# A change to a kernel

A Trainium2 kernel in Tile for eight cores. Each change is traced through the code before it is run; then its result is given, and at the end why.

## The inputs

From the reference program:

~~~python
D_MODEL = 2048
BATCH = 1
SEQ = 256
DEPTH = 1
CHUNK = 64
NORM_EPS = 1e-6
GDN_HEADS = 8
GDN_HEAD_DIM = 128
GDN_WIDTH = GDN_HEADS * GDN_HEAD_DIM
GDN_CONV = 4
ATT_HEADS = 8
ATT_HEAD_DIM = 128
ATT_WIDTH = ATT_HEADS * ATT_HEAD_DIM
ATT_LEFT_CHUNKS = 8
BAND = (ATT_LEFT_CHUNKS + 1) * CHUNK
REL_MAX = 256
REL_SIZE = REL_MAX + CHUNK
D_FF = 5504
IN_SPLIT = (GDN_WIDTH, GDN_WIDTH, GDN_WIDTH, GDN_WIDTH, GDN_HEADS, GDN_HEADS,
            ATT_WIDTH, ATT_WIDTH, ATT_WIDTH, D_MODEL, D_MODEL)
IN_WIDTH = sum(IN_SPLIT)
kernel_name = "hybrid_gdn_chunkattn_macaron_block"
_drawn_inputs = setup_float32
def setup_float32(seed: int = 0) -> dict:
    key = jax.random.key(0)
    ks = jax.random.split(key, 24)
    f32 = jnp.float32
    L = DEPTH
    nrm = lambda k, shape, fan_in: jax.random.normal(k, shape, f32) * (fan_in ** -0.5)
    gain = lambda k, shape: 1.0 + 0.02 * jax.random.normal(k, shape, f32)
    dt = jnp.exp(jax.random.uniform(ks[8], (L, GDN_HEADS), f32, math.log(1e-3), math.log(1e-1)))
    return {
        "x": jax.random.normal(ks[0], (BATCH, SEQ, D_MODEL), f32),
        "ffn1_norm": gain(ks[1], (L, D_MODEL)),
        "ffn1_w_gate": nrm(ks[2], (L, D_MODEL, D_FF), D_MODEL),
        "ffn1_w_up": nrm(ks[3], (L, D_MODEL, D_FF), D_MODEL),
        "ffn1_w_down": nrm(ks[4], (L, D_FF, D_MODEL), D_FF),
        "mix_norm": gain(ks[5], (L, D_MODEL)),
        "w_in": nrm(ks[6], (L, D_MODEL, IN_WIDTH), D_MODEL),
        "gdn_conv": nrm(ks[7], (L, GDN_CONV, 3 * GDN_WIDTH), GDN_CONV),
        "gdn_A_log": jnp.log(jax.random.uniform(ks[9], (L, GDN_HEADS), f32, 1.0, 16.0)),
        "gdn_dt_bias": dt + jnp.log(-jnp.expm1(-dt)),
        "gdn_out_norm": gain(ks[10], (L, GDN_HEAD_DIM)),
        "att_q_norm": gain(ks[11], (L, ATT_HEAD_DIM)),
        "att_k_norm": gain(ks[12], (L, ATT_HEAD_DIM)),
        "att_rel_bias": 0.1 * jax.random.normal(ks[13], (L, ATT_HEADS, REL_SIZE), f32),
        "w_branch_gdn": nrm(ks[14], (L, GDN_WIDTH, D_MODEL), GDN_WIDTH),
        "w_branch_att": nrm(ks[15], (L, ATT_WIDTH, D_MODEL), ATT_WIDTH),
        "w_out": nrm(ks[16], (L, D_MODEL, D_MODEL), D_MODEL),
        "ffn2_norm": gain(ks[17], (L, D_MODEL)),
        "ffn2_w_gate": nrm(ks[18], (L, D_MODEL, D_FF), D_MODEL),
        "ffn2_w_up": nrm(ks[19], (L, D_MODEL, D_FF), D_MODEL),
        "ffn2_w_down": nrm(ks[20], (L, D_FF, D_MODEL), D_FF),
    }
def setup_float32(seed=0):
    import zlib
    import numpy as np
    out = dict(_drawn_inputs(seed))
    spreads = {}
    factors = {'ffn1_norm': 5.903,
     'mix_norm': 5.132,
     'gdn_out_norm': 8.0,
     'att_q_norm': 8.0,
     'att_k_norm': 8.0,
     'att_rel_bias': 29.238,
     'ffn2_norm': 22.304}
    for name, (base, spread) in spreads.items():
        noise = np.random.default_rng([zlib.crc32(name.encode()), seed]).standard_normal(out[name].shape)
        drawn = base * np.exp(spread * noise) if base else spread * noise
        out[name] = __import__('jax').numpy.asarray(drawn.astype(out[name].dtype))
    for name, factor in factors.items():
        out[name] = (out[name] * factor).astype(out[name].dtype)
    return out
def setup_inputs():
    return {k: jnp.asarray(v).astype(jnp.bfloat16) for k, v in setup_float32(0).items()}
~~~

## The kernel

This version passes the check below. Parts that the changes do not touch are left out, as marked.

~~~python
import numpy as np
import concourse.bass as bass
from concourse import mybir
F32 = mybir.dt.float32
BF = mybir.dt.bfloat16
H16 = mybir.dt.float16
ACT = mybir.ActivationFunctionType
OP = mybir.AluOpType
AX = mybir.AxisListType
ALL = ("core_a", "core_b", "hbm")
T = 256
EPS = 1e-6
NF = 5
TAIL = 48
def input_shard_spec():
    col = (None, None, ALL)
    return {
        "ffn1_w_gate": col, "ffn1_w_up": col, "ffn1_w_down": col,
        "ffn2_w_gate": col, "ffn2_w_up": col, "ffn2_w_down": col,
        "w_branch_gdn": col, "w_branch_att": col, "w_out": col,
        "mix_norm": (None, ALL), "ffn2_norm": (None, ALL),
        "gdn_A_log": (None, ALL), "gdn_dt_bias": (None, ALL),
        "att_rel_bias": (None, ALL, None),
    }
def _tables():
    sel = np.zeros((8, 128, 2), np.float32)
    for p in range(8):
        for r in range(8):
            sel[p, r * 16 + p, 0] = 1
            sel[p, r * 16 + 8 + p, 1] = 1
    return sel
def kernel(tc, ins, outs):
    nc = tc.nc
    PE, DVE, SC, GP, SP = nc.tensor, nc.vector, nc.scalar, nc.gpsimd, nc.sync
    G = [list(range(8))]
# ... lines 36 to 40 left out
    with contextlib.ExitStack() as es:
        sb = es.enter_context(tc.sbuf_pool(name="sb", bufs=1))
        ps = es.enter_context(tc.psum_pool(name="ps", bufs=1))
        def S(shape, dt, name, tag=None, bufs=None):
            kw = {}
            if tag:
                kw["tag"] = tag
            if bufs:
                kw["bufs"] = bufs
            return sb.tile(shape, dt, name=name, **kw)
        cnt = [0]
        def acc():
            cnt[0] += 1
            return ps.tile([128, 2, T], F32, name=f"acc{cnt[0]}", tag="acc", bufs=4)
        def misc(shape=(128, 512), dt=F32):
            cnt[0] += 1
            return ps.tile(list(shape), dt, name=f"misc{cnt[0]}", tag="misc", bufs=3)
        def att(shape=(128, 512), dt=F32):
            cnt[0] += 1
            return ps.tile(list(shape), dt, name=f"att{cnt[0]}", tag="att", bufs=1)
        C = {"order": False}
        def pe(i):
            if C["order"]:
                dep(i, C.get("pe"), False)
                C["pe"] = i
            return i
        def mm(o, l, r, start, stop):
            return pe(PE.matmul(o, l, r, start=start, stop=stop))
        def mma(o, l, r, start, stop):
            return pe(PE.matmul(o, l, r, start=start, stop=stop, skip_group_check=True))
        def tr(o, i, ident):
            return pe(PE.transpose(o, i, ident))
        def dep(ins, on, sync=True):
            if on is not None:
                tc.add_manual_dep(ins.ins, on.ins.name, mybir.DependencyInfo(
                    mybir.DependencyClass.Sync if sync else mybir.DependencyClass.NoSync,
                    mybir.DependencyReason.DATA), reason="order")
        flight = []
        def load(dst, src, kb, on=None, window=2048, **kw):
            i = SP.dma_start(out=dst, in_=src, **kw)
            dep(i, on)
            tot = kb
            for j_, k_ in reversed(flight):
                if tot + k_ > window:
                    dep(i, j_)
                    break
                tot += k_
            flight.append((i, kb))
            return i
# ... lines 90 to 99 left out
        MC = [(0, 384), (384, 304)]
        def load_gu(pre, i, nm, on=None, split=4, window=2048):
            o, n = MC[i]
            w = S([128, 16, n], BF, f"{pre}{nm}{i}", tag=f"w{nm}{i}")
            k = 16 // split
            parts = []
            for q in range(split):
                parts.append(lambda q=q: load(w[:, q * k:(q + 1) * k, :], ins[f"{pre}_w_{nm}"][0, q * k * 128:(q + 1) * k * 128, o:o + n]
                                              .rearrange("(k p) c -> p k c", p=128), 4 * n // split, on, window))
            return w, parts
        def issue(parts):
            for f in parts:
                f()
        def load_d(pre, p, on=None, window=2048):
            v = ins[f"{pre}_w_down"][0].rearrange("(r f) c -> f r c", r=8)
            n = 128 if p < NF else TAIL
            w = S([n, 8, 256], BF, f"{pre}dn{p}", tag=f"wdn{p}")
            load(w[:], v[p * 128:p * 128 + n], 512, on, window)
            return w
        K = {}
        def consts():
            SP.dma_start(out=nrow[0:2, :], in_=ins["mix_norm"][0, :].rearrange("(k p) -> k p", p=128))
            SP.dma_start(out=nrow[2:4, :], in_=ins["ffn2_norm"][0, :].rearrange("(k p) -> k p", p=128))
            for i, n in enumerate(("att_q_norm", "att_k_norm", "gdn_out_norm")):
                SP.dma_start(out=nrow[4 + i:5 + i, :], in_=ins[n][0:1, :])
            xo = S([128, 2, 256], BF, "xo")
            SP.dma_start(out=xo[:], in_=ins["x"][0, :, bass.ds(pid * 256, 256)].rearrange("(t p) c -> p t c", p=128))
            sel = S([128, 2], F32, "sel")
            SP.dma_start(out=sel[:], in_=sel_d[bass.ds(pid * 128, 128), :])
            alog = S([128, 1], BF, "alog")
            SP.dma_start(out=alog[:], in_=bass.AP(ins["gdn_A_log"], 0, [[0, 128], [1, 1]]), allow_slow_non_contiguous=True)
            dtb = S([128, 1], BF, "dtb")
            SP.dma_start(out=dtb[:], in_=bass.AP(ins["gdn_dt_bias"], 0, [[0, 128], [1, 1]]), allow_slow_non_contiguous=True)
            cwr = S([12, 128], BF, "cwr")
            for i in range(3):
                SP.dma_start(out=cwr[i * 4:i * 4 + 4, :], in_=ins["gdn_conv"][0, :, bass.ds(pid * 128 + i * 1024, 128)])
            rel = ins["att_rel_bias"]
            Ha = S([128, 128], BF, "Ha")
            Hb = S([128, 128], BF, "Hb")
            GP.memset(Ha[:], -1e30)
            SP.dma_start(out=Ha[0:64, 64:128], in_=bass.AP(rel, 0, [[1, 64], [1, 64]]))
            SP.dma_start(out=Ha[64:128, :], in_=bass.AP(rel, 0, [[1, 64], [1, 128]]))
            SP.dma_start(out=Hb[:], in_=bass.AP(rel, 64, [[1, 128], [1, 128]]))
            wab = S([128, 2, 16], BF, "wab")
            SP.dma_start(out=wab[:], in_=ins["w_in"][0][bass.ds(pid * 256, 256), 4096:4112].rearrange("(k p) c -> p k c", p=128))
            K.update(xo=xo, sel=sel, alog=alog, dtb=dtb, cwr=cwr, Ha=Ha, Hb=Hb, wab=wab)
        wg1, wu1 = [], []
        for i in range(2):
            g_, gp_ = load_gu("ffn1", i, "gate", None, 4, 6144)
            u_, up_ = load_gu("ffn1", i, "up", None, 4, 6144)
            wg1.append(g_)
            wu1.append(u_)
            for x_, y_ in zip(gp_, up_):
                issue([x_, y_])
        consts()
        wd1 = [load_d("ffn1", p, None, 1536) for p in range(6)]
        win = ins["w_in"][0]
        segs = {"gq": 0, "gk": 1024, "gv": 2048, "gz": 3072, "aq": 4112, "ak": 5136, "av": 6160}
        wi = {}
        xo, sel, alog, dtb, cwr, Ha, Hb, wab = [K[n] for n in ("xo", "sel", "alog", "dtb", "cwr", "Ha", "Hb", "wab")]
        def load_seg(n, on=None, half=None):
            if n not in wi:
                wi[n] = S([128, 16, 128], BF, "wi_" + n, tag="wi_" + n)
            ks = slice(0, 16) if half is None else slice(half * 8, half * 8 + 8)
            load(wi[n][:, ks, :], win[ks.start * 128:ks.stop * 128, bass.ds(pid * 128 + segs[n], 128)]
                 .rearrange("(k p) c -> p k c", p=128), 1024 if half is None else 512, on)
        def load_gate(n, o, on=None):
            w = S([128, 16, 256], BF, "wi_" + n)
            load(w[:], win[:, bass.ds(pid * 256 + o, 256)].rearrange("(k p) c -> p k c", p=128), 1024, on)
            wi[n] = w
        wbr = {}
        def load_br(n, on=None):
            if not wbr:
                C["wbr"] = S([128, 2, 8, 256], BF, "wbr", tag="wx")
            w = C["wbr"][:, len(wbr)]
            load(w, ins["w_branch_" + n][0].rearrange("(h p) c -> p h c", p=128), 512, on)
            wbr[n] = w
# ... lines 177 to 192 left out
        onesb = S([128, 128], BF, "onesb")
        GP.memset(onesb[:], 1.0)
        onesf = S([128, 128], F32, "onesf")
# ... lines 196 to 198 left out
        LN = lambda o, i, scale=1.0: sact(out=o, in_=i, func=ACT.Ln, bias=epsc[:], scale=scale)
        def rs(o, i, scale, tmp):
            LN(tmp, i, scale)
            return sact(out=o, in_=tmp, func=ACT.Exp, scale=-0.5)
        def sigmoid(v, src):
            sact(out=v, in_=src, func=ACT.Exp, scale=-1.0)
            sact(out=v, in_=v, func=ACT.Ln, bias=onesf[:, 0:1])
            sact(out=v, in_=v, func=ACT.Exp, scale=-1.0)
        tab = {"pre": None}
        def table(name, after=None):
            i = SC.preload_act_table_set(name)
            dep(i, after, False)
            tab["pre"] = i
        def sact(**kw):
            i = SC.activation(**kw)
            dep(i, tab["pre"], False)
            return i
        tn = ["L128", "L64", "U64", "L32", "U32", "Ld", "Ud", "caus", "J"]
        masks = S([128, len(tn), 128], BF, "masks")
        M = {n: masks[:, i, :] for i, n in enumerate(tn)}
        def make_masks():
            def asel(v, pattern, op, base, cm):
                GP.affine_select(out=v, in_=v, pattern=pattern, compare_op=op, fill=0.0, base=base, channel_multiplier=cm)
# ... lines 222 to 249 left out
        DVE.tensor_copy(out=n1f[:], in_=pn[:])
        wt = S([128, 16, 112], BF, "wt")
        GP.memset(wt[:, :, 48:64], 0.0)
        hT = S([128, 16, T], BF, "hT", tag="big8a")
# ... lines 254 to 268 left out
        for t in range(2):
            dep(sact(out=junk[:], in_=xt[t], func=ACT.Square, accum_out=ssq0[:, t:t + 1]), lastev, False)
        def bcast_row(colap, dst):
            p = misc()
            for t in range(2):
                mm(p[:, t * 128:(t + 1) * 128], colap[:, t:t + 1].to_broadcast([128, 128]), idf, start=True, stop=True)
            DVE.tensor_copy(out=dst, in_=p[:, 0:256])
# ... lines 276 to 280 left out
        table("silu_and_others", last_exp)
        def ffn_up(pre, wg, wu, rhs_of, halves, rbc, cc, recvs, acts, after=None, mid=None):
            for gi_, ms in enumerate(((0, 1, 2), (3, 4, 5))):
                banks = {m: acc() for m in ms}
                started = set()
                def part(m, h, kts):
                    cs = slice(0, T) if h is None else slice(h * 128, (h + 1) * 128)
                    for kt in kts:
                        st = m not in started
                        started.add(m)
                        r = rhs_of(kt, h)
                        c = (m - ms[0]) * 128
                        if m < 5:
                            mma(banks[m][:, 0, cs], wg[gi_][:, kt, c:c + 128], r, st, kt == 15)
                            C["part"] = mma(banks[m][:, 1, cs], wu[gi_][:, kt, c:c + 128], r, False, kt == 15)
                        else:
                            mma(banks[m][0:112, 0, cs], wt[:, kt, :], r, st, kt == 15)
                if gi_ == 1:
                    for q in range(4):
                        qs = slice(q * 4, q * 4 + 4)
                        DVE.tensor_copy(out=wt[:, qs, 0:48], in_=wg[1][:, qs, 256:304])
                        DVE.tensor_copy(out=wt[:, qs, 64:112], in_=wu[1][:, qs, 256:304])
                    hs = [None]
                else:
                    hs = halves
                if pre == "f1":
                    for q in range(4):
                        for m in (ms if gi_ == 0 else (3, 4)):
                            part(m, None, range(q * 4, q * 4 + 4))
                    if gi_ == 1:
                        part(5, None, range(16))
                else:
                    for h in hs:
                        for m in ms:
                            part(m, h, range(16))
                        if h == 0:
                            mid(C["part"])
                for m in ms:
                    n = 128 if m < 5 else TAIL
                    g = S([n, T], F32, pre + f"g{m}", tag="ffg", bufs=2)
                    u = S([n, T], F32, pre + f"u{m}", tag="ffu", bufs=2)
                    a = S([n, T], BF, pre + f"a{m}", tag=f"ffa{m}")
                    gp = banks[m][0:n, 0, :]
                    up, rb = (banks[m][:, 1, :], rbc) if m < 5 else (banks[m][64:112, 0, :], rbc[64:112])
                    DVE.tensor_tensor(out=g[:], in0=gp, in1=rbc[0:n], op=OP.mult)
                    C["silu"] = sact(out=g[:], in_=g[:], func=ACT.Silu)
                    DVE.tensor_tensor(out=u[:], in0=up, in1=rb, op=OP.mult)
                    fin_ = DVE.tensor_tensor(out=a[:], in0=g[:], in1=u[:], op=OP.mult)
                    inc = cc.remote_dma_broadcast_einops(acts[m][:], a[:], remote_sem=recvs[m],
                                                         repeat="R p f -> S p R f")
                    cc.wait_inc(recvs[m], inc, acquire=[acts[m][:]])
                    if after:
                        after(m, fin_)
        def act_tiles(pre):
            return [S([128 if m < 5 else TAIL, 8, T], BF, f"{pre}act{m}", tag=f"act{m}") for m in range(6)]
        acts1 = act_tiles("f1")
        st1 = S([8, T], F32, "st1")
        abg = S([128, T], F32, "abg", tag="abg")
        oatt_all = S([128, 8, T], BF, "oatt_all", tag="of0")
        ogdn_all = S([128, 2, 8, 128], BF, "ogdn_all", tag="of1")
# ... lines 341 to 344 left out
        def coll(shared, n):
            with tc.collective(replica_groups=G, shared_outs=[s_[:] for s_ in shared], sems=n) as cc:
                C["cc"], C["s"] = cc, list(cc.sems)
                yield cc
        def send(dst, src, pat="R p f -> S p R f"):
            s = C["s"].pop()
            d = dst if isinstance(dst, bass.AP) else dst[:]
            inc = C["cc"].remote_dma_broadcast_einops(d, src if isinstance(src, bass.AP) else src[:], remote_sem=s, repeat=pat)
            C["cc"].wait_inc(s, inc, acquire=[d])
        wg2, wu2, wd2 = [None] * 2, [None] * 2, [None] * 6
        with coll(shared, 13) as cc:
            recvs = [C["s"].pop() for _ in range(6)]
            def after1(m, on):
                if m == 5:
                    load_seg("gk", on)
            ffn_up("f1", wg1, wu1, lambda kt, h: hT[:, kt, :], [None], rbc1, cc, recvs, acts1, after1)
            table("natural_log_exp_and_others", C["silu"])
            pn = misc((128, 7), BF)
# ... lines 363 to 387 left out
            def residual_send(pre, yb, coef, base, normf, xall, st, with_ab=None, after=None):
                xT = base
                wc = S([128, 2], F32, pre + "wc")
                DVE.tensor_scalar(out=wc[:], in0=normf, scalar1=coef, scalar2=None, op0=OP.mult)
                xw = [S([128, T], F32, pre + f"xw{j}", tag="ffg", bufs=2) for j in range(2)]
                for j in range(2):
                    DVE.tensor_scalar(out=xw[j][:], in0=base[:, j, :], scalar1=normf[:, j:j + 1], scalar2=None,
                                      op0=OP.mult)
                pay = [S([128, T], BF, pre + f"pay{j}", tag=f"pay{j}") for j in range(2)]
                sq = S([128, 2, T], BF, pre + "sq", tag="sq")
                sp_ps = misc()
                if with_ab is not None:
                    ab_ps = misc()
                for j in range(2):
                    pi = DVE.scalar_tensor_tensor(out=pay[j][:], in0=yb[j][:, 0, :], scalar=wc[:, j:j + 1],
                                                  in1=xw[j][:], op0=OP.mult, op1=OP.add)
                    send(xall[j], pay[j])
                    if j == 0:
                        load_seg("gq", pi, 0)
                    DVE.scalar_tensor_tensor(out=xT[:, j, :], in0=yb[j][:, 0, :], scalar=coef, in1=base[:, j, :],
                                             op0=OP.mult, op1=OP.add)
                    sact(out=sq[:, j, :], in_=xT[:, j, :], func=ACT.Square)
                    mma(sp_ps[:, 0:256], onesb[:], sq[:, j, :], j == 0, j == 1)
                    if with_ab is not None:
                        mma(ab_ps[0:16, 0:256], with_ab[:, j, :], pay[j][:], j == 0, j == 1)
                ss = S([1, T], F32, pre + "ss", tag="ss")
                DVE.tensor_copy(out=ss[:], in_=sp_ps[0:1, 0:256])
                send(st, ss, "R p f -> S (R p) f")
                if with_ab is not None:
                    abp = S([16, T], F32, pre + "abp")
                    pi = DVE.tensor_copy(out=abp[:], in_=ab_ps[0:16, 0:256])
                    send(abg, abp, "R p f -> S (R p) f")
                if after:
                    after(1, pi)
                return xT
            def stats(pre, st, rbc, on):
                p = misc()
                for t in range(2):
                    C["st"] = mm(p[:, t:t + 1], st[:, t * 128:(t + 1) * 128], onesf[0:8, 0:1], start=True, stop=True)
                    dep(C["st"], on, False)
                tm = S([128, 2], F32, pre + "tm")
                rc = S([128, 2], F32, pre + "rc")
                C["exp"] = rs(rc[:], p[:, 0:2], 1.0 / 2048, tm[:])
                bcast_row(rc, rbc)
                return rc
            def after_x1(j, on):
                load_seg("gq", on, 1)
                load_seg("gv")
                load_seg("aq")
            x1T = residual_send("x1", yb, 0.5, xoT, nmixf, x1all, st1, wab, after_x1)
            for n in ("ak", "av", "gz"):
                load_seg(n)
            load_gate("ga", 9232)
            load_gate("gg", 7184)
            wo = S([128, 16, 256], BF, "wo")
            load_br("att")
            load_br("gdn")
            load(wo[:], ins["w_out"][0].rearrange("(k p) c -> p k c", p=128), 1024)
# ... lines 446 to 452 left out
            H = [slice(0, 128), slice(128, 256)]
            def first(bank):
                st = bank.name not in opened
                opened.add(bank.name)
                return st
            def proj(bank, h, w, j, rs_=range(8)):
                for r in rs_:
                    mma(bank[:, h, :], w[:, 2 * r + j, :], x1all[j][:, r, :], first(bank), j == 1 and r == 7)
            def projv(bank, h, w, j, t):
                for r in range(8):
                    mma(bank[:, h, H[t]], x1all[j][:, r, H[t]], w[:, 2 * r + j, :], first(bank), j == 1 and r == 7)
            units, done = [], set()
            def unit(name, size, fn):
                units.append((name, size, fn))
            def fill(n):
                while n > 0 and units:
                    name, size, fn = units.pop(0)
                    fn()
                    done.add(name)
                    n -= size
            def need(name):
                while name not in done:
                    assert units, name
                    fill(1)
            B = {}
            def bank(n):
                if n not in B:
                    B[n] = acc()
                return B[n]
            def proj_units(n, bn, h):
                for j in range(2):
                    for x in range(2):
                        unit(f"{n}{j}{x}", 4, lambda j=j, x=x: proj(bank(bn), h, wi[n], j, range(4 * x, 4 * x + 4)))
            AR = {}
            dsz = {F32: 4, BF: 2, H16: 2}
            def arena(name, tag, nbytes):
                AR[name] = [S([128, nbytes // 2], BF, "ar_" + name, tag=tag), 0, nbytes]
            def V(name, dt, *shape):
                if name not in AR:
                    arena(name, "wi_" + name, 4096)
                t_, o, cap = AR[name]
                n = int(np.prod(shape))
                nb = n * dsz[dt]
                assert o + nb <= cap, (name, o, nb, cap)
                AR[name][1] = o + nb
                v = t_[:, o // 2:(o + nb) // 2]
                if dt is not BF:
                    v = v.bitcast(dt)
                if len(shape) == 2:
                    v = v.rearrange("p (a b) -> p a b", b=shape[1])
                elif len(shape) == 3:
                    v = v.rearrange("p (a b c) -> p a b c", b=shape[1], c=shape[2])
                return v
            T_ = {}
            def att_norm():
                aqk = V("gq", F32, 2, 256)
                DVE.tensor_tensor(out=aqk, in0=B["C"][:], in1=rbc2[:].unsqueeze(1).to_broadcast([128, 2, T]), op=OP.mult)
                asq = V("gv", BF, 512)
                sact(out=asq, in_=aqk.rearrange("p s t -> p (s t)"), func=ACT.Square)
                T_.update(aqk=aqk, asq=asq)
# ... lines 513 to 526 left out
            def att_v():
                vtok = S([128, 2, 128], H16, "vtok", tag="ffa3")
                for t in range(2):
                    DVE.tensor_scalar(out=vtok[:, t, :], in0=B["D"][:, 0, H[t]], scalar1=rc2[:, t:t + 1],
                                      scalar2=None, op0=OP.mult)
                T_["vtok"] = vtok
# ... lines 533 to 552 left out
            def att_tr():
                pt = att((128, 3, 128), H16)
                for i, (qt, kb) in enumerate(((0, 0), (1, 0), (1, 1))):
                    tr(pt[:, i, :], T_["prb"][qt][:, H[kb]], idh)
                PT = S([128, 3, 128], H16, "PT")
                DVE.tensor_copy(out=PT[:], in_=pt[:])
                T_["PT"] = PT
            def att_out():
                vtok, PT = T_["vtok"], T_["PT"]
                p = att()
                mma(p[:, 0:128], vtok[:, 0, :], PT[:, 0, :], True, True)
                mma(p[:, 128:256], vtok[:, 0, :], PT[:, 1, :], False, False)
                mma(p[:, 128:256], vtok[:, 1, :], PT[:, 2, :], False, True)
                oatt = S([128, T], BF, "oatt", tag="ffa0")
                DVE.tensor_copy(out=oatt[:], in_=p[:, 0:256])
                send(oatt_all, oatt)
            def z_gate():
                zf = V("gv", F32, 256)
                DVE.tensor_tensor(out=zf, in0=B["D"][:, 1, :], in1=rbc2[:], op=OP.mult)
                ze = V("gv", F32, 256)
                sigmoid(ze, zf)
                DVE.scalar_tensor_tensor(out=zf, in0=zf, scalar=nf[:, 6:7], in1=ze, op0=OP.mult, op1=OP.mult)
                T_["zf"] = zf
            def gate_mm(h, n, c, j):
                b = bank(f"G{h}")[:].rearrange("p a (b t) -> p (a b) t", t=128)
                s = {"ga": 0, "gg": 2}[n] + c
                for r in range(8):
                    mma(b[:, s, :], wi[n][:, 2 * r + j, c * 128:c * 128 + 128], x1all[j][:, r, H[h]], first(bank(f"G{h}")),
                        j == 1 and r == 7)
            gates = {}
            def gate_fin(h):
                s_ = V("aq", F32, 4, 128)
                DVE.tensor_tensor(out=s_, in0=B[f"G{h}"][:].rearrange("p a (b t) -> p (a b) t", t=128),
                                  in1=rbc2[:, H[h]].unsqueeze(1).to_broadcast([128, 4, 128]), op=OP.mult)
                sigmoid(s_, s_)
                gates[h] = s_
            def gate_units(h):
                for n in ("ga", "gg"):
                    for c in range(2):
                        for j in range(2):
                            unit(f"{n}{h}{c}{j}", 4, lambda n=n, c=c, j=j: gate_mm(h, n, c, j))
                unit(f"gates{h}", 0, lambda: gate_fin(h))
            proj_units("gq", "A", 0)
            proj_units("gv", "B", 0)
            proj_units("aq", "C", 0)
            proj_units("ak", "C", 1)
            unit("A1", 0, att_norm)
            for j in range(2):
                for t in range(2):
                    unit(f"av{j}{t}", 4, lambda j=j, t=t: projv(bank("D"), 0, wi["av"], j, t))
                    if (j, t) == (0, 1):
                        unit("A2", 2, att_norm2)
            unit("A3", 0, att_v)
            proj_units("gz", "D", 1)
            units.insert(-2, ("A4", 3, att_scores))
            unit("z", 0, z_gate)
            gate_units(0)
            k_ = [u[0] for u in units].index("ga010")
            units.insert(k_, ("A5", 2, att_tr))
            k_ = [u[0] for u in units].index("gg000")
            units.insert(k_, ("A6", 2, att_out))
            bA = bank("A")
            for j in range(2):
                proj(bA, 1, wi["gk"], j)
            bank("B")
            rbc2 = S([128, T], F32, "rbc2")
            rc2 = stats("s1", st1, rbc2[:], None)
            for i in range(6):
                arena(f"s{i}", f"act{i}", 4096)
            arena("big", "big8a", 8192)
# ... lines 623 to 631 left out
            def conv_in(n):
                s, b, h = src[n]
                DVE.tensor_tensor(out=xp[:, s, 4:4 + T], in0=B[b][:, h, :], in1=rbc2[:], op=OP.mult)
            def conv(n):
                s = src[n][0]
                cps[n] = misc()
                o = cps[n][:, 0:256]
                for k in range(4):
                    mma(o, dg[:, s * 4 + k, :], xp[:, s, k + 1:k + 1 + T], k == 0, k == 3)
            def silu(n):
                o = cps[n][:, 0:256]
                e = V("big", F32, 256)
                sigmoid(e, o)
                y[n] = V("s3", H16, 256)
                DVE.tensor_tensor(out=y[n], in0=e, in1=o, op=OP.mult)
            qk = {}
            sqs = bscf[:, 784:784 + 512]
            def l2sq(n):
                sq_ = sqs[:, 0:256] if n == "k" else sqs[:, 256:512]
                sact(out=sq_, in_=y[n], func=ACT.Square)
                return sq_
            def l2n(n, sq_):
                p = misc()
                mm(p[:, 0:256], onesb[:], sq_, start=True, stop=True)
                rn = V("big", F32, 256)
                LN(rn, p[:, 0:256])
                if n == "q":
                    sact(out=rn, in_=rn, func=ACT.Exp, scale=-0.5, bias=lnq[:])
                else:
                    sact(out=rn, in_=rn, func=ACT.Exp, scale=-0.5)
                qk[n] = V("s3", H16, 256)
                DVE.tensor_tensor(out=qk[n], in0=y[n], in1=rn, op=OP.mult)
# ... lines 664 to 689 left out
            U = U_t[:]
# ... lines 691 to 705 left out
            E = V("s0", H16, 2, 128)
# ... lines 707 to 729 left out
            PW = [V("s4", H16, 2, 2, 128) for _ in range(2)]
            XX = [V("s4", H16, 2, 2, 128) for _ in range(2)]
# ... lines 732 to 742 left out
            def lm(n):
                for o, a_ in (("L", eL), ("U", eT)):
                    if n + o == "128U":
                        continue
                    EM[o + n] = V("s1" if n != "64" else "s0", H16, 2, 128)
                    GP.tensor_tensor(out=EM[o + n], in0=a_, in1=bc2(M[o + n]), op=OP.mult)
                    Lm[o + n] = V("s5", H16, 2, 128)
                    GP.tensor_tensor(out=Lm[o + n], in0=kks, in1=EM[o + n], op=OP.mult)
            def prod(lev, lhs, rhs):
                p = misc()
                pv = p[:].rearrange("p (s t i) -> p s t i", s=2, t=2)
                for sd in range(2):
                    for t in range(2):
                        mm(pv[:, sd, t], lhs[:, 1 - sd, t], rhs[:, sd, t], start=True, stop=True)
                return pv
            def power(lev):
                pv = prod(lev, PW[lev % 2], PW[lev % 2])
                for sd in range(2):
                    SC.copy(out=PW[(lev + 1) % 2][:, sd], in_=pv[:, sd])
            def accum(lev):
                pv = prod(lev, PW[lev % 2], XX[(lev + 1) % 2])
                DVE.tensor_tensor(out=XX[lev % 2], in0=pv, in1=XX[(lev + 1) % 2], op=OP.add)
            fill(4)
            power(0)
            lm("32")
            fill(4)
            conv("v")
            power(1)
            accum(1)
            silu("v")
            fill(4)
            l2n("q", sq_)
            qT = qk["q"]
            power(2)
            accum(2)
            fill(4)
            accum(3)
            lm("64")
            lm("128")
            cT = V("s2", H16, 2, 128)
            GP.tensor_tensor(out=cT, in0=E, in1=bc2(M["caus"]), op=OP.mult)
            eG1 = V("s0", H16, 128)
# ... lines 785 to 788 left out
            beG = S([128, 1], F32, "beG")
            sact(out=beG[:], in_=Gc[:, 1:2], func=ACT.Exp)
            DVE.tensor_tensor(out=beG[:], in0=beG[:], in1=beta[:, 1:2], op=OP.mult)
            fill(4)
            Tm, Tt = XX[1][:, 0], XX[1][:, 1]
            AqT = None
            for n in ("32", "64", "128"):
                last = n == "128"
                X = V("big", H16, 2, 128)
# ... lines 798 to 802 left out
                if not last:
                    Y = V("big", H16, 2, 128)
                    p2 = misc()
                    pv2 = p2[:, 0:256].rearrange("p (t i) -> p t i", t=2)
                    for t in range(2):
                        mm(pv2[:, t], Lm["U" + n][:, t, :], Tm[:, t, :], start=True, stop=True)
                    sact(out=Y, in_=pv2, func=ACT.Copy, scale=-1.0)
                fill(4)
                nT = V("s3", H16, 2, 128)
                p = misc()
                pv = p[:, 0:256].rearrange("p (t i) -> p t i", t=2)
                for t in range(2):
                    mma(pv[:, t], idh, Tt[:, t, :], t == 0, False)
                for t in range(2):
                    mma(pv[:, t], Tm[:, t, :], X[:, t, :], False, True)
                DVE.tensor_copy(out=nT, in_=pv)
                if not last:
# ... lines 820 to 822 left out
                    for t in range(2):
                        mma(pv2[:, t], idh, Tm[:, t, :], t == 0, False)
                    for t in range(2):
                        mma(pv2[:, t], Tt[:, t, :], Y[:, t, :], False, True)
                    SC.copy(out=nM, in_=pv2)
                    Tm = nM
                Tt = nT
                fill(4)
                if n == "32":
                    p = misc((128, 512), H16)
                    for t in range(2):
# ... lines 834 to 852 left out
            p0 = misc()
            mm(p0[:, 0:128], Tt[:, 0, :], vb0, start=True, stop=True)
            uw1 = V("s2", H16, 2, 128)
            p1 = misc()
            mm(p1[:, 0:256], Tt[:, 1, :], vk1, start=True, stop=True)
            DVE.tensor_copy(out=u0, in_=p0[:, 0:128])
            SC.copy(out=uw1, in_=p1[:, 0:256].rearrange("p (t i) -> p t i", t=2))
            fill(4)
            S1 = V("s5", H16, 128)
            p0 = misc()
            mm(p0[:, 0:128], kdec0, u0, start=True, stop=True)
            po = [misc(), None]
            mma(po[0][:, 0:128], u0, AqT[:, 0, :], True, True)
            HT = V("s5", H16, 128)
            p1 = misc()
# ... lines 868 to 876 left out
            def gdn_out(h):
                sact(out=osq[:, H[h]], in_=po[h][:, 0:128], func=ACT.Square)
                DVE.tensor_tensor(out=oz[:, H[h]], in0=po[h][:, 0:128], in1=zf[:, H[h]], op=OP.mult)
            def gdn_out2(h):
                pn2 = misc()
                mm(pn2[:, 0:128], onesb[:], osq[:, H[h]], start=True, stop=True)
                rs(orn[:, H[h]], pn2[:, 0:128], 1.0 / 128, orn[:, H[h]])
                DVE.tensor_tensor(out=og[h][:], in0=oz[:, H[h]], in1=orn[:, H[h]], op=OP.mult)
                send(ogdn_all[:, h], og[h])
            gdn_out(0)
            fill(4)
            po[1] = misc()
            mma(po[1][:, 0:128], uw1[:, 0, :], AqT[:, 1, :], True, False)
            mma(po[1][:, 0:128], S1, HT, False, True)
            gdn_out2(0)
            gdn_out(1)
            fill(4)
            gdn_out2(1)
            need("gates0")
        mall = S([128, 2, 8, 2, 128], BF, "mall", tag="wgate1")
        x1w = [S([128, T], F32, f"x1w{j}", tag="ffg", bufs=2) for j in range(2)]
        for j in range(2):
            GP.tensor_scalar(out=x1w[j][:], in0=x1T[:, j, :], scalar1=nf2f[:, j:j + 1], scalar2=None, op0=OP.mult)
        mg = [S([128, 2, 128], BF, f"mg{h}", tag=f"mgfo{h}") for h in range(2)]
        def br(h, n):
            b = bank(f"P{h}")
            bv = b[:].rearrange("p a (b t) -> p (a b) t", t=128)
            o = 0 if n == "att" else 2
            for j in range(2):
                for r in range(8):
                    mma(bv[:, o + j, :], wbr[n][:, r, j * 128:(j + 1) * 128],
                        oatt_all[:, r, H[h]] if n == "att" else ogdn_all[:, h, r, :], first(b), r == 7)
            t_ = V("ak", F32, 2, 128)
            DVE.tensor_tensor(out=t_, in0=bv[:, o:o + 2, :], in1=gates[h][:, o:o + 2, :], op=OP.mult)
            return t_
        with coll([mall], 2) as cc:
            gate_units(1)
            t1 = [None, None]
            need("ga110")
            t1[0] = br(0, "att")
            need("gg100")
            t2 = br(0, "gdn")
            mgi = DVE.tensor_tensor(out=mg[0][:], in0=t2, in1=t1[0], op=OP.add)
            send(mall[:, 0].rearrange("p r j t -> p r (j t)"), mg[0][:].rearrange("p j t -> p (j t)"))
            need("gates1")
            t1[1] = br(1, "att")
            t2 = br(1, "gdn")
            mgi = DVE.tensor_tensor(out=mg[1][:], in0=t2, in1=t1[1], op=OP.add)
            send(mall[:, 1].rearrange("p r j t -> p r (j t)"), mg[1][:].rearrange("p j t -> p (j t)"))
        for p in range(2):
            wd2[p] = load_d("ffn2", p, mgi, 800)
        x2all = S([128, 2, 8, 2, 128], BF, "x2all", tag="xa")
        st2 = S([8, 2, 128], F32, "st2", tag="abg")
        x2T = x1T
        rbc3 = S([128, T], F32, "rbc3", tag="rbc13")
        sqh = []
        with coll([x2all, st2], 4) as cc:
# ... lines 934 to 949 left out
            for h in range(2):
# ... lines 951 to 955 left out
                send(st2[:, h, :], ss, "R p f -> S (R p) f")
            g1, g1p = load_gu("ffn2", 1, "gate", pi, 4, 1200)
            u1, u1p = load_gu("ffn2", 1, "up", pi, 4, 1200)
            wg2[1], wu2[1] = g1, u1
            for i in range(4):
                g1p[i]()
                u1p[i]()
            for p in range(2, 6):
                wd2[p] = load_d("ffn2", p, None, 1536)
        C["order"] = False
        acts2 = act_tiles("f2")
        fin = [S([128, 8, 256], BF, f"fin{t}", tag=f"of{t}") for t in range(2)]
        with tc.collective(replica_groups=G, shared_outs=[s[:] for s in acts2 + fin], sems=8) as cc:
            sems = list(cc.sems)
            recvs = [sems.pop() for _ in range(6)]
            def rhs2(kt, h):
                return x2all[:, :, kt // 2, kt % 2, :] if h is None else x2all[:, h, kt // 2, kt % 2, :]
            def mid(on):
                stats("s2", st2[:].rearrange("r h t -> r (h t)"), rbc3[:], on)
                table("silu_and_others", C["exp"])
            ffn_up("f2", wg2, wu2, rhs2, [0, 1], rbc3, cc, recvs, acts2, None, mid)
            x2k = S([128, 2, 2, 128], F32, "x2k", tag="wi_gk")
            p = misc()
# ... lines 979 to 997 left out
~~~

## The check

Each version is built for the chip and then run in the instruction-level simulator with its race detector on. The run must end, and the outputs must be finite and agree with the reference within bounds. A version can fail by a data race, a semaphore race, a deadlock, NaN or inf, wrong values, a read of memory that it has not written, or a refusal by the build. The simulator fills memory that was never written with NaN and refuses most reads of bytes that still belong to an earlier tile. Tile gives a tile its slot at its first write; tiles of one tag take their slots in the order in which the code first writes them, while other ready work may be reordered; a deadlock over slots is found when the kernel is built. The race detector takes semaphore waits and drains, with what follows from them, as order. Queue order serves between TensorE's matmuls and transposes, except in the row-tile case below; on another engine it does not order a compute instruction's write after an earlier compute instruction's read, whatever the distance. It also counts as data races, when nothing orders them, two engines on one PSUM bank and 32-partition quadrant, reads included; two matmuls from different row tiles of one tiling mode into one bank and quadrant; and two Pool instructions in which different Q7 cores both read or both write the same 16 partitions, the cores being counted from each operand's start partition. A wait on an engine's compute instruction covers its earlier compute instructions. Most reads of SBUF or PSUM bytes last written under another tensor's name are refused, padding included.

## Change 1, to the kernel above

~~~diff
--- before.py
+++ after.py
@@ -152,7 +152,7 @@
             for x_, y_ in zip(gp_, up_):
                 issue([x_, y_])
         consts()
-        wd1 = [load_d("ffn1", p, None, 1536) for p in range(6)]
+        wd1 = [load_d("ffn1", p, None, 1536) if p < 3 else None for p in range(6)]
         win = ins["w_in"][0]
         segs = {"gq": 0, "gk": 1024, "gv": 2048, "gz": 3072, "aq": 4112, "ak": 5136, "av": 6160}
         wi = {}
@@ -160,9 +160,9 @@
         def load_seg(n, on=None, half=None):
             if n not in wi:
                 wi[n] = S([128, 16, 128], BF, "wi_" + n, tag="wi_" + n)
-            ks = slice(0, 16) if half is None else slice(half * 8, half * 8 + 8)
+            ks = slice(0, 16) if half is None else slice(half * 4, half * 4 + 4)
             load(wi[n][:, ks, :], win[ks.start * 128:ks.stop * 128, bass.ds(pid * 128 + segs[n], 128)]
-                 .rearrange("(k p) c -> p k c", p=128), 1024 if half is None else 512, on)
+                 .rearrange("(k p) c -> p k c", p=128), 1024 if half is None else 256, on)
         def load_gate(n, o, on=None):
             w = S([128, 16, 256], BF, "wi_" + n)
             load(w[:], win[:, bass.ds(pid * 256 + o, 256)].rearrange("(k p) c -> p k c", p=128), 1024, on)
@@ -355,8 +355,12 @@
         with coll(shared, 13) as cc:
             recvs = [C["s"].pop() for _ in range(6)]
             def after1(m, on):
+                if m >= 3:
+                    wd1[m] = load_d("ffn1", m, on, 2048)
                 if m == 5:
-                    load_seg("gk", on)
+                    load_seg("gk")
+                    load_seg("gq", None, 0)
+                    load_seg("gq", None, 1)
             ffn_up("f1", wg1, wu1, lambda kt, h: hT[:, kt, :], [None], rbc1, cc, recvs, acts1, after1)
             table("natural_log_exp_and_others", C["silu"])
             pn = misc((128, 7), BF)
@@ -403,7 +407,7 @@
                                                   in1=xw[j][:], op0=OP.mult, op1=OP.add)
                     send(xall[j], pay[j])
                     if j == 0:
-                        load_seg("gq", pi, 0)
+                        load_seg("gq", pi, 2)
                     DVE.scalar_tensor_tensor(out=xT[:, j, :], in0=yb[j][:, 0, :], scalar=coef, in1=base[:, j, :],
                                              op0=OP.mult, op1=OP.add)
                     sact(out=sq[:, j, :], in_=xT[:, j, :], func=ACT.Square)
@@ -420,20 +424,26 @@
                 if after:
                     after(1, pi)
                 return xT
-            def stats(pre, st, rbc, on):
+            def stats(st, rbc, on):
+                p = misc()
+                dep(mm(p[:, 0:256], onesf[0:8, :], st, start=True, stop=True), on, False)
+                C["exp"] = rs(rbc, p[:, 0:256], 1.0 / 2048, rbc)
+            def stats_col(pre, st):
                 p = misc()
                 for t in range(2):
-                    C["st"] = mm(p[:, t:t + 1], st[:, t * 128:(t + 1) * 128], onesf[0:8, 0:1], start=True, stop=True)
-                    dep(C["st"], on, False)
+                    mm(p[:, t:t + 1], st[:, t * 128:(t + 1) * 128], onesf[0:8, 0:1], start=True, stop=True)
                 tm = S([128, 2], F32, pre + "tm")
                 rc = S([128, 2], F32, pre + "rc")
-                C["exp"] = rs(rc[:], p[:, 0:2], 1.0 / 2048, tm[:])
-                bcast_row(rc, rbc)
+                rs(rc[:], p[:, 0:2], 1.0 / 2048, tm[:])
                 return rc
             def after_x1(j, on):
-                load_seg("gq", on, 1)
+                load_seg("gq", on, 3)
                 load_seg("gv")
                 load_seg("aq")
+            def keep_warm(n):
+                p = att()
+                for _ in range(n):
+                    mm(p[:, 0:256], onesb[:], hT[:, 0, :], start=True, stop=True)
             x1T = residual_send("x1", yb, 0.5, xoT, nmixf, x1all, st1, wab, after_x1)
             for n in ("ak", "av", "gz"):
                 load_seg(n)
@@ -568,7 +578,7 @@
                 send(oatt_all, oatt)
             def z_gate():
                 zf = V("gv", F32, 256)
-                DVE.tensor_tensor(out=zf, in0=B["D"][:, 1, :], in1=rbc2[:], op=OP.mult)
+                DVE.tensor_tensor(out=zf, in0=B["B"][:, 1, :], in1=rbc2[:], op=OP.mult)
                 ze = V("gv", F32, 256)
                 sigmoid(ze, zf)
                 DVE.scalar_tensor_tensor(out=zf, in0=zf, scalar=nf[:, 6:7], in1=ze, op0=OP.mult, op1=OP.mult)
@@ -580,18 +590,19 @@
                     mma(b[:, s, :], wi[n][:, 2 * r + j, c * 128:c * 128 + 128], x1all[j][:, r, H[h]], first(bank(f"G{h}")),
                         j == 1 and r == 7)
             gates = {}
-            def gate_fin(h):
-                s_ = V("aq", F32, 4, 128)
-                DVE.tensor_tensor(out=s_, in0=B[f"G{h}"][:].rearrange("p a (b t) -> p (a b) t", t=128),
-                                  in1=rbc2[:, H[h]].unsqueeze(1).to_broadcast([128, 4, 128]), op=OP.mult)
+            def gate_fin(n, h):
+                s_ = V("aq", F32, 2, 128)
+                o = 0 if n == "ga" else 1
+                DVE.tensor_tensor(out=s_, in0=B[f"G{h}"][:, o, :].rearrange("p (b t) -> p b t", t=128),
+                                  in1=rbc2[:, H[h]].unsqueeze(1).to_broadcast([128, 2, 128]), op=OP.mult)
                 sigmoid(s_, s_)
-                gates[h] = s_
+                gates[n, h] = s_
             def gate_units(h):
                 for n in ("ga", "gg"):
                     for c in range(2):
                         for j in range(2):
                             unit(f"{n}{h}{c}{j}", 4, lambda n=n, c=c, j=j: gate_mm(h, n, c, j))
-                unit(f"gates{h}", 0, lambda: gate_fin(h))
+                    unit(f"{n}{h}", 0, lambda n=n: gate_fin(n, h))
             proj_units("gq", "A", 0)
             proj_units("gv", "B", 0)
             proj_units("aq", "C", 0)
@@ -603,7 +614,7 @@
                     if (j, t) == (0, 1):
                         unit("A2", 2, att_norm2)
             unit("A3", 0, att_v)
-            proj_units("gz", "D", 1)
+            proj_units("gz", "B", 1)
             units.insert(-2, ("A4", 3, att_scores))
             unit("z", 0, z_gate)
             gate_units(0)
@@ -611,12 +622,14 @@
             units.insert(k_, ("A5", 2, att_tr))
             k_ = [u[0] for u in units].index("gg000")
             units.insert(k_, ("A6", 2, att_out))
+            keep_warm(10)
             bA = bank("A")
             for j in range(2):
                 proj(bA, 1, wi["gk"], j)
             bank("B")
             rbc2 = S([128, T], F32, "rbc2")
-            rc2 = stats("s1", st1, rbc2[:], None)
+            stats(st1[:], rbc2[:], None)
+            rc2 = stats_col("s1", st1)
             for i in range(6):
                 arena(f"s{i}", f"act{i}", 4096)
             arena("big", "big8a", 8192)
@@ -762,20 +775,20 @@
             def accum(lev):
                 pv = prod(lev, PW[lev % 2], XX[(lev + 1) % 2])
                 DVE.tensor_tensor(out=XX[lev % 2], in0=pv, in1=XX[(lev + 1) % 2], op=OP.add)
-            fill(4)
+            fill(6)
             power(0)
             lm("32")
-            fill(4)
+            fill(6)
             conv("v")
             power(1)
             accum(1)
             silu("v")
-            fill(4)
+            fill(6)
             l2n("q", sq_)
             qT = qk["q"]
             power(2)
             accum(2)
-            fill(4)
+            fill(6)
             accum(3)
             lm("64")
             lm("128")
@@ -789,7 +802,7 @@
             beG = S([128, 1], F32, "beG")
             sact(out=beG[:], in_=Gc[:, 1:2], func=ACT.Exp)
             DVE.tensor_tensor(out=beG[:], in0=beG[:], in1=beta[:, 1:2], op=OP.mult)
-            fill(4)
+            fill(6)
             Tm, Tt = XX[1][:, 0], XX[1][:, 1]
             AqT = None
             for n in ("32", "64", "128"):
@@ -807,7 +820,7 @@
                     for t in range(2):
                         mm(pv2[:, t], Lm["U" + n][:, t, :], Tm[:, t, :], start=True, stop=True)
                     sact(out=Y, in_=pv2, func=ACT.Copy, scale=-1.0)
-                fill(4)
+                fill(6)
                 nT = V("s3", H16, 2, 128)
                 p = misc()
                 pv = p[:, 0:256].rearrange("p (t i) -> p t i", t=2)
@@ -827,7 +840,7 @@
                     SC.copy(out=nM, in_=pv2)
                     Tm = nM
                 Tt = nT
-                fill(4)
+                fill(6)
                 if n == "32":
                     p = misc((128, 512), H16)
                     for t in range(2):
@@ -857,7 +870,7 @@
             mm(p1[:, 0:256], Tt[:, 1, :], vk1, start=True, stop=True)
             DVE.tensor_copy(out=u0, in_=p0[:, 0:128])
             SC.copy(out=uw1, in_=p1[:, 0:256].rearrange("p (t i) -> p t i", t=2))
-            fill(4)
+            fill(6)
             S1 = V("s5", H16, 128)
             p0 = misc()
             mm(p0[:, 0:128], kdec0, u0, start=True, stop=True)
@@ -884,47 +897,51 @@
                 DVE.tensor_tensor(out=og[h][:], in0=oz[:, H[h]], in1=orn[:, H[h]], op=OP.mult)
                 send(ogdn_all[:, h], og[h])
             gdn_out(0)
-            fill(4)
+            fill(6)
             po[1] = misc()
             mma(po[1][:, 0:128], uw1[:, 0, :], AqT[:, 1, :], True, False)
             mma(po[1][:, 0:128], S1, HT, False, True)
             gdn_out2(0)
             gdn_out(1)
-            fill(4)
+            fill(6)
             gdn_out2(1)
-            need("gates0")
+            need("gg0")
         mall = S([128, 2, 8, 2, 128], BF, "mall", tag="wgate1")
         x1w = [S([128, T], F32, f"x1w{j}", tag="ffg", bufs=2) for j in range(2)]
         for j in range(2):
             GP.tensor_scalar(out=x1w[j][:], in0=x1T[:, j, :], scalar1=nf2f[:, j:j + 1], scalar2=None, op0=OP.mult)
         mg = [S([128, 2, 128], BF, f"mg{h}", tag=f"mgfo{h}") for h in range(2)]
-        def br(h, n):
-            b = bank(f"P{h}")
-            bv = b[:].rearrange("p a (b t) -> p (a b) t", t=128)
-            o = 0 if n == "att" else 2
+        def br_att():
+            b = acc()
             for j in range(2):
                 for r in range(8):
-                    mma(bv[:, o + j, :], wbr[n][:, r, j * 128:(j + 1) * 128],
-                        oatt_all[:, r, H[h]] if n == "att" else ogdn_all[:, h, r, :], first(b), r == 7)
+                    mma(b[:, j, :], wbr["att"][:, r, j * 128:(j + 1) * 128], oatt_all[:, r, :], first(b), r == 7)
+            return b
+        def br_gdn(h):
+            b = acc()
+            bv = b[:, :, 0:128]
+            for j in range(2):
+                for r in range(8):
+                    mma(bv[:, j, :], wbr["gdn"][:, r, j * 128:(j + 1) * 128], ogdn_all[:, h, r, :], first(b), r == 7)
             t_ = V("ak", F32, 2, 128)
-            DVE.tensor_tensor(out=t_, in0=bv[:, o:o + 2, :], in1=gates[h][:, o:o + 2, :], op=OP.mult)
-            return t_
+            DVE.tensor_tensor(out=t_, in0=bv, in1=gates["gg", h], op=OP.mult)
+            i = DVE.tensor_tensor(out=mg[h][:], in0=t_, in1=t1[h], op=OP.add)
+            send(mall[:, h].rearrange("p r j t -> p r (j t)"), mg[h][:].rearrange("p j t -> p (j t)"))
+            return i
+        t1 = [None, None]
+        def att_gated(h):
+            t1[h] = V("ak", F32, 2, 128)
+            DVE.tensor_tensor(out=t1[h], in0=ba[:, :, H[h]], in1=gates["ga", h], op=OP.mult)
         with coll([mall], 2) as cc:
             gate_units(1)
-            t1 = [None, None]
-            need("ga110")
-            t1[0] = br(0, "att")
-            need("gg100")
-            t2 = br(0, "gdn")
-            mgi = DVE.tensor_tensor(out=mg[0][:], in0=t2, in1=t1[0], op=OP.add)
-            send(mall[:, 0].rearrange("p r j t -> p r (j t)"), mg[0][:].rearrange("p j t -> p (j t)"))
-            need("gates1")
-            t1[1] = br(1, "att")
-            t2 = br(1, "gdn")
-            mgi = DVE.tensor_tensor(out=mg[1][:], in0=t2, in1=t1[1], op=OP.add)
-            send(mall[:, 1].rearrange("p r j t -> p r (j t)"), mg[1][:].rearrange("p j t -> p (j t)"))
-        for p in range(2):
-            wd2[p] = load_d("ffn2", p, mgi, 800)
+            need("ga1")
+            ba = br_att()
+            att_gated(0)
+            br_gdn(0)
+            need("gg1")
+            att_gated(1)
+            mgi = br_gdn(1)
+            keep_warm(8)
         x2all = S([128, 2, 8, 2, 128], BF, "x2all", tag="xa")
         st2 = S([8, 2, 128], F32, "st2", tag="abg")
         x2T = x1T
@@ -960,7 +977,7 @@
             for i in range(4):
                 g1p[i]()
                 u1p[i]()
-            for p in range(2, 6):
+            for p in range(6):
                 wd2[p] = load_d("ffn2", p, None, 1536)
         C["order"] = False
         acts2 = act_tiles("f2")
@@ -971,7 +988,7 @@
             def rhs2(kt, h):
                 return x2all[:, :, kt // 2, kt % 2, :] if h is None else x2all[:, h, kt // 2, kt % 2, :]
             def mid(on):
-                stats("s2", st2[:].rearrange("r h t -> r (h t)"), rbc3[:], on)
+                stats(st2[:].rearrange("r h t -> r (h t)"), rbc3[:], on)
                 table("silu_and_others", C["exp"])
             ffn_up("f2", wg2, wu2, rhs2, [0, 1], rbc3, cc, recvs, acts2, None, mid)
             x2k = S([128, 2, 2, 128], F32, "x2k", tag="wi_gk")
~~~

### Trace

1. The hunks, in order.
 - `wd1`: only p < 3 is loaded up front; entries 3 to 5 start as None.
 - `load_seg`: a part is now 4 of the 16 k-slices, 256 KiB.
 - `after1`: loads `wd1[3..5]` (tags wdn3 to wdn5), then gk, then gq parts 0 and 1.
 - `residual_send` and `after_x1`: gq parts 2 and 3.
 - `stats`: one broadcast matmul; new `stats_col`; new `keep_warm` (tag att, reads `onesb` and `hT`).
 - z moves from bank D half 1 to bank B half 1.
 - `gate_fin` is split per branch; units are renamed ga0, gg0, ga1, gg1.
 - `keep_warm(10)` goes before gk's projection; `stats` and `stats_col` are called in turn.
 - `fill(4)` becomes `fill(6)`.
 - The branch products become `br_att` and `br_gdn`, with `keep_warm(8)` after them; the early wd2 loads move.

2. Is every row of wd1 and gq loaded? `after1` runs for m = 0 to 5 and assigns `wd1[3]`, `wd1[4]`, `wd1[5]` in the same list, before `ffn_up` returns. For gq, `slice(half * 4, half * 4 + 4)` gives 0:4, 4:8, 8:12 and 12:16 for parts 0 to 3. All 16 slices of the [128, 16, 128] tile are written, under the name wi_gq. The other segments pass half=None and load 0:16. The wd2 loop now covers `range(6)`, so entries 0 and 1 are still filled, only later.

3. Is the new `stats` legal? `onesf[0:8, :]` is [8, 128] and `st` is [8, 256], both F32, so the product is [128, 256] with the column sum on every row. `rs(rbc, p[:, 0:256], 1/2048, rbc)` writes Ln into rbc, then applies Exp in place. This is the same value that `bcast_row` produced. `stats_col` writes p columns 0 and 1 before reading them. `C["st"]` is no longer written; no printed line reads it.

4. Does z in bank B clear or spoil v? `proj_units("gv", "B", 0)` precedes `proj_units("gz", "B", 1)`. `first` returns True only for the first gv matmul, so the gz matmuls go without start. By the Trainium skill's PSUM page, a matmul without `first_mm` overwrites where the bit is clear and adds where it is set. The start cleared the whole 2 KiB bank, and gv sets only columns 0 to 255. The first gz write to columns 256 to 511 therefore overwrites and the rest add. `z_gate` reads `B["B"][:, 1, :]`, matching. DVE reads against PE writes of that bank are kept apart by Tile's bank-level tracking.

5. Do unit names and arenas still fit? The names ga000, ga001, ga010, ga011, ga0, gg000 and so on exist, so both `.index` calls succeed. `need("gg0")`, `need("ga1")` and `need("gg1")` name real units, and A6 sits before gg000, so oatt is sent inside the first collective. Its thirteen semaphores still serve 6 + 2 + 1 + 1 + 1 + 2. Arena aq takes four views of 1024 bytes where it took two of 2048. Arena ak takes t1 twice and t_ twice, 4096 bytes as before. Neither total grows.

6. Do acc slots suffice? A, B, C and D fill four slots, and G0 needs a freed one. `l2sq` and `l2n` of q and k come after their `conv_in`, and the printed fills sit past those stages, so A can be freed. At the end G1, ba and the two gdn banks make four. Each is read by DVE without needing a fifth tile. Closed.

7. Who owns the bytes that `keep_warm` reads? `mm(p[:, 0:256], onesb[:], hT[:, 0, :], ...)` reads hT, created by `hT = S([128, 16, T], BF, "hT", tag="big8a")`. The pool has bufs=1, so big8a has one slot of 8192 bytes. In `keep_warm(10)` the read comes before `arena("big", "big8a", 8192)`, so hT still holds the slot and those matmuls merely delay its release. That call is sound.

8. And `keep_warm(8)`? It is called after `br_gdn(1)`. By then the code has written the big arena many times: `e = V("big", F32, 256)` with `sigmoid(e, o)` in `silu`, `rn` in `l2n`, X and Y in the merge loop. The arena tile takes the slot at its first write, so hT must be released first. A tile's release depends on all its accessors, which now include the eight late matmuls. The first write of ar_big therefore waits for `keep_warm(8)`.

9. Could those eight matmuls be scheduled ahead of the arena's first write, which would undo the cycle? `mm` goes through `pe`, which, under `C["order"]`, adds an edge from the preceding PE instruction. The later `C["order"] = False` shows that ordering is on in this stretch; the line that turns it on is left out. With the chain on, `keep_warm(8)` follows the `br_gdn(1)` matmuls and all GDN matmuls before them. `l2n` writes `rn` in big, then `qk`, and matmuls consume values made from it; the merge loop's `mma(pv[:, t], Tm[:, t, :], X[:, t, :], False, True)` reads X, a big view. Those matmuls need the arena's first write, which needs hT released, which needs `keep_warm(8)`, which is chained behind those matmuls. The cycle closes.

10. Does any line rebind hT or give it another slot? The printed lines have one hT, and the closure names it directly. Tag big8a has no bufs override at hT or in `arena`. Reading the arena's bytes under the name hT is not what Tile would do silently: the late read is recorded as an access of hT, so the outcome is a wait rather than a stale read.

11. Remaining places. The att tag has one slot. The warm tile of step 7 is written and never read, and its release follows its matmuls, so the att tiles after it can proceed. `mgi` is still defined by `br_gdn(1)`.

12. Weighing. Loads, banks, arenas and unit names close. The fault is `keep_warm(8)` reading hT, which keeps the only slot that the big arena needs. The wait runs in a circle through the PE order, so the forecast is a slot deadlock found when the kernel is built. The remaining doubt is the unprinted line that sets the order and whether the late read might be refused as a released tile instead.

Verdict before the run: it deadlocks (chance of passing: 4 in 100).

### Result

The version deadlocked.

~~~text
concourse.bass_interp.DeadlockException: Deadlock detected!
Tile ar_big_792 (needed by I-814, InstActivation from kernel.py::213) is waiting for a slot of tag 'big8a' of pool 'sb' (bufs=1); all of that tag's slots are held by hT_218.
If the tiles on a line above must be live at the same time, raise bufs= for their tag or give some of them another tag.
Core 0, ins I-815, InstActivation from kernel.py::213 deadlocked waiting for instruction I-814, InstActivation from kernel.py::213 to complete in instruction I-815
Core 0, ins I-816, InstActivation from kernel.py::213 deadlocked waiting for instruction I-815, InstActivation from kernel.py::213 to complete in instruction I-816
Core 0, ins I-817, InstTensorTensor from kernel.py::659 deadlocked waiting for instruction I-814, InstActivation from kernel.py::213 to complete in instruction I-817
Core 0, ins I-817, InstTensorTensor from kernel.py::659 deadlocked waiting for instruction I-816, InstActivation from kernel.py::213 to complete in instruction I-817
Core 0, ins I-818, InstActivation from kernel.py::213 deadlocked waiting for instruction I-817, InstTensorTensor from kernel.py::659 to complete in instruction I-818
Core 0, ins I-869, InstMatmult from kernel.py::68 deadlocked waiting for instruction I-818, InstActivation from kernel.py::213 to complete in instruction I-869
Core 0, ins I-870, InstActivation from kernel.py::213 deadlocked waiting for instruction I-869, InstMatmult from kernel.py::68 to complete in instruction I-870
Core 0, ins I-872, InstTensorTensor from kernel.py::676 deadlocked waiting for instruction I-817, InstTensorTensor from kernel.py::659 to complete in instruction I-872
Core 0, ins I-872, InstTensorTensor from kernel.py::676 deadlocked waiti
~~~

## Trying a fix

Steps 8 and 9 found this fault: `ar_big_792`, first written by I-814, waits for the `big8a` slot that `hT_218` holds through `keep_warm(8)`. I-869 is a matmul stuck behind it. The late call needs a live operand; the message is cut after I-872.

~~~diff
--- before.py
+++ after.py
@@ -441,8 +441,8 @@
                 load_seg("gv")
                 load_seg("aq")
-            def keep_warm(n):
+            def keep_warm(n, r):
                 p = att()
                 for _ in range(n):
-                    mm(p[:, 0:256], onesb[:], hT[:, 0, :], start=True, stop=True)
+                    mm(p[:, 0:256], onesb[:], r, start=True, stop=True)
             x1T = residual_send("x1", yb, 0.5, xoT, nmixf, x1all, st1, wab, after_x1)
             for n in ("ak", "av", "gz"):
@@ -623,5 +623,5 @@
             k_ = [u[0] for u in units].index("gg000")
             units.insert(k_, ("A6", 2, att_out))
-            keep_warm(10)
+            keep_warm(10, hT[:, 0, :])
             bA = bank("A")
             for j in range(2):
@@ -942,5 +942,5 @@
             att_gated(1)
             mgi = br_gdn(1)
-            keep_warm(8)
+            keep_warm(8, oatt_all[:, 0, :])
         x2all = S([128, 2, 8, 2, 128], BF, "x2all", tag="xa")
         st2 = S([8, 2, 128], F32, "st2", tag="abg")
~~~

The last reads of `hT` are now in `keep_warm(10)`, before the big arena's first write, so `big8a` can be released. `oatt_all[:, 0, :]` is [128, 256] in BF, already read by `br_att`, and holds tag of0 until `fin`, so no slot or byte total grows. The eight products still go to an unread att tile. A fault hidden behind the build deadlock, in left-out lines or the moved loads, is the main remaining risk; a pass is likelier. Chance of passing: 83 in 100.

The patched version passed the check.

The run confirms that with `oatt_all` as the late operand the build orders every instruction and the outputs agree; the patched version was not run on a chip. It cures the fault and keeps both warm-up calls. `br_att` already needs `oatt_all`, so no new arrival is awaited; the release of tag `of0` now also waits for those eight products. The printed code shows no other late read of `hT`.

## Why change 1 failed

By Tile's rule a tile keeps its slot until its last accessor, and on a tag with one slot the next tile of the tag takes that slot at its first write. On a tag with one slot, every read of the earlier tile must therefore be able to finish before work that needs the later one. Before the change, no printed line reads `hT` after the first FFN, so its slot passed to the big arena without a circle.

On a chip. The build stops while the instructions are being ordered, so no program exists and nothing reaches a chip.

The trace in hindsight. The forecast was right, and by the true cause. Steps 7 to 9 decided it. The arena bytes and the thirteen semaphores recount correctly, and the four gq parts cover all 16 slices. Two statements off the deciding path are false. Step 1 gives a part of `load_seg` as 256 KiB: 4 x 128 x 128 BF elements are 128 KiB, and 256 is only the `kb` weight passed to `load`. Step 6 puts the printed fills past the `l2n` stages, but three of them stand before `l2n("q", sq_)`. Step 9 rested on the left-out line that turns `C["order"]` on; the message shows the stall but not that edge. Step 12's doubt, refusal as a released tile, is settled: the late read kept the slot held. The conclusions on z in bank B, unit names, acc slots and the split gates are supported by the patched version, which passed with all of those lines kept.

To carry over. When a helper adds a read of an existing tile and is called late, check whether a later tile of its tag must take that tile's slot (on a tag with one slot, the next tile does) and is needed by work that is ordered before that call.
